# Start-up of the layer kernel: input loading, tensor-engine warm-up, and finer interleaving of the first x and weight splits

A Trainium2 kernel in raw Bass, reviewed for correctness before it was run.

## The reference

~~~python
import jax, jax.numpy as jnp
from jax import lax
import numpy as np
D_MODEL = 1024
BATCH = 1
SEQ = 512
DEPTH = 1
ATT_HEADS = 8
ATT_HEAD_DIM = 64
ATT_WIDTH = ATT_HEADS * ATT_HEAD_DIM
ROPE_FRACTION_DIV = 4
ATT_ROPE_DIM = ATT_HEAD_DIM // ROPE_FRACTION_DIV
ROPE_THETA = 500000.0
IDX_HEADS = 4
IDX_DIM = 64
IDX_ROPE_DIM = IDX_DIM // ROPE_FRACTION_DIV
TOPK_MAX = 256
Q_BLOCK = 128
RET_HEADS = 4
RET_QK_DIM = 64
RET_V_DIM = 128
RET_QK_WIDTH = RET_HEADS * RET_QK_DIM
RET_V_WIDTH = RET_HEADS * RET_V_DIM
RET_CHUNK = 128
RET_THETA = 10000.0
MIX_WIDTH = ATT_WIDTH + RET_V_WIDTH
SPLITS = (ATT_WIDTH, ATT_WIDTH, ATT_WIDTH, ATT_WIDTH,
          IDX_HEADS * IDX_DIM, IDX_DIM, IDX_HEADS,
          RET_QK_WIDTH, RET_QK_WIDTH, RET_V_WIDTH, RET_V_WIDTH)
IN_WIDTH = 4 * ATT_WIDTH + IDX_HEADS * IDX_DIM + IDX_DIM + IDX_HEADS + 2 * RET_QK_WIDTH + 2 * RET_V_WIDTH
EPS = 1e-6
kernel_name = "hymba_dsa_retention_gated_layer"
def rms_norm(x, g):
    xf = x.astype(jnp.float32)
    y = xf * lax.rsqrt(jnp.mean(xf * xf, axis=-1, keepdims=True) + EPS)
    return (y * g.astype(jnp.float32)).astype(x.dtype)
def rotary(x, pos, rot_dim, theta):
    half = rot_dim // 2
    inv = 1.0 / (theta ** (jnp.arange(half, dtype=jnp.float32) / half))
    ang = pos.astype(jnp.float32)[:, None] * inv[None, :]
    cos = jnp.cos(ang)[:, None, :]
    sin = jnp.sin(ang)[:, None, :]
    xr = x[..., :rot_dim].astype(jnp.float32)
    x1, x2 = xr[..., :half], xr[..., half:]
    rot = jnp.concatenate([x1 * cos - x2 * sin, x2 * cos + x1 * sin], axis=-1).astype(x.dtype)
    return jnp.concatenate([rot, x[..., rot_dim:]], axis=-1)
def dsa_attention(q, k, v, q_idx, k_idx, w_idx, topk):
    B, S, H, hd = q.shape
    n_blocks = S // Q_BLOCK
    s_pos = jnp.arange(S)
    k_idx_f = k_idx.astype(jnp.float32)
    def block(i):
        start = i * Q_BLOCK
        qb = lax.dynamic_slice_in_dim(q, start, Q_BLOCK, axis=1)
        qib = lax.dynamic_slice_in_dim(q_idx, start, Q_BLOCK, axis=1)
        wb = lax.dynamic_slice_in_dim(w_idx, start, Q_BLOCK, axis=1)
        t = start + jnp.arange(Q_BLOCK)
        logits = jnp.einsum('bqhd,bsd->bqhs', qib.astype(jnp.float32), k_idx_f) * (IDX_DIM ** -0.5)
        score = jnp.einsum('bqh,bqhs->bqs', wb.astype(jnp.float32) * (IDX_HEADS ** -0.5),
                           jax.nn.relu(logits))
        causal = s_pos[None, :] <= t[:, None]
        score = jnp.where(causal[None], score, -jnp.inf)
        _, sel = lax.top_k(score, topk)
        valid = sel <= t[None, :, None]
        kg = jax.vmap(lambda kb, ib: kb[ib])(k, sel)
        vg = jax.vmap(lambda vb, ib: vb[ib])(v, sel)
        att = jnp.einsum('bqhd,bqkhd->bhqk', qb.astype(jnp.float32),
                         kg.astype(jnp.float32)) * (hd ** -0.5)
        att = jnp.where(valid[:, None], att, -jnp.inf)
        p = jax.nn.softmax(att, axis=-1)
        out = jnp.einsum('bhqk,bqkhd->bqhd', p, vg.astype(jnp.float32))
        return out.astype(q.dtype)
    outs = lax.map(block, jnp.arange(n_blocks))
    return outs.transpose(1, 0, 2, 3, 4).reshape(B, S, H, hd)
def retention(q, k, v):
    B, S, H, dk = q.shape
    dv = v.shape[-1]
    C = RET_CHUNK
    N = S // C
    gamma = 1.0 - 2.0 ** (-5.0 - jnp.arange(H, dtype=jnp.float32))
    log_g = jnp.log(gamma)
    qf = q.astype(jnp.float32).reshape(B, N, C, H, dk)
    kf = (k.astype(jnp.float32) * (dk ** -0.5)).reshape(B, N, C, H, dk)
    vf = v.astype(jnp.float32).reshape(B, N, C, H, dv)
    idx = jnp.arange(C, dtype=jnp.float32)
    diff = idx[:, None] - idx[None, :]
    decay = jnp.where(diff[None] >= 0,
                      jnp.exp(log_g[:, None, None] * jnp.maximum(diff, 0.0)[None]), 0.0)
    scores = jnp.einsum('bnihd,bnjhd->bnhij', qf, kf) * decay[None, None]
    inner = jnp.einsum('bnhij,bnjhe->bnihe', scores, vf)
    zeta = jnp.exp(log_g[:, None] * (C - 1.0 - idx)[None, :])
    kv = jnp.einsum('bnjhd,hj,bnjhe->bnhde', kf, zeta, vf)
    g_chunk = jnp.exp(log_g * C)[None, :, None, None]
    def step(state, kv_n):
        return state * g_chunk + kv_n, state
    _, r_prev = lax.scan(step, jnp.zeros((B, H, dk, dv), jnp.float32), kv.transpose(1, 0, 2, 3, 4))
    r_prev = r_prev.transpose(1, 0, 2, 3, 4)
    xi = jnp.exp(log_g[:, None] * (idx + 1.0)[None, :])
    cross = jnp.einsum('bnihd,hi,bnhde->bnihe', qf, xi, r_prev)
    out = (inner + cross).reshape(B, S, H, dv)
    out = out * lax.rsqrt(jnp.mean(out * out, axis=-1, keepdims=True) + EPS)
    return out.astype(q.dtype)
def setup_inputs(seed: int = 0) -> dict:
    key = jax.random.key(seed)
    kx, kg, kin, kout, kf = jax.random.split(key, 5)
    x = jax.random.normal(kx, (BATCH, SEQ, D_MODEL), jnp.float32)
    norm_gain = 1.0 + 0.02 * jax.random.normal(kg, (DEPTH, D_MODEL), jnp.float32)
    w_in = jax.random.normal(kin, (DEPTH, D_MODEL, IN_WIDTH), jnp.float32) * (D_MODEL ** -0.5)
    w_out = jax.random.normal(kout, (DEPTH, MIX_WIDTH, D_MODEL), jnp.float32) * (MIX_WIDTH ** -0.5)
    final_gain = 1.0 + 0.02 * jax.random.normal(kf, (D_MODEL,), jnp.float32)
    return {"x": x, "norm_gain": norm_gain, "w_in": w_in, "w_out": w_out, "final_gain": final_gain}
def reference(x, norm_gain, w_in, w_out, final_gain):
    B, S, _ = x.shape
    pos = jnp.arange(S)
    topk = min(TOPK_MAX, S // 4)
    split_points = np.cumsum(SPLITS)[:-1].tolist()
    h = x
    for layer in range(DEPTH):
        u = rms_norm(h, norm_gain[layer])
        z = jnp.einsum('bsd,de->bse', u, w_in[layer])
        (q_a, k_a, v_a, g_a, q_i, k_i, w_i, q_r, k_r, v_r, g_r) = jnp.split(z, split_points, axis=-1)
        q_a = rotary(q_a.reshape(B, S, ATT_HEADS, ATT_HEAD_DIM), pos, ATT_ROPE_DIM, ROPE_THETA)
        k_a = rotary(k_a.reshape(B, S, ATT_HEADS, ATT_HEAD_DIM), pos, ATT_ROPE_DIM, ROPE_THETA)
        v_a = v_a.reshape(B, S, ATT_HEADS, ATT_HEAD_DIM)
        q_i = rotary(q_i.reshape(B, S, IDX_HEADS, IDX_DIM), pos, IDX_ROPE_DIM, ROPE_THETA)
        k_i = rotary(k_i.reshape(B, S, 1, IDX_DIM), pos, IDX_ROPE_DIM, ROPE_THETA)[:, :, 0, :]
        y_a = dsa_attention(q_a, k_a, v_a, q_i, k_i, w_i, topk).reshape(B, S, ATT_WIDTH)
        y_a = y_a * jax.nn.silu(g_a)
        q_r = rotary(q_r.reshape(B, S, RET_HEADS, RET_QK_DIM), pos, RET_QK_DIM, RET_THETA)
        k_r = rotary(k_r.reshape(B, S, RET_HEADS, RET_QK_DIM), pos, RET_QK_DIM, RET_THETA)
        v_r = v_r.reshape(B, S, RET_HEADS, RET_V_DIM)
        y_r = retention(q_r, k_r, v_r).reshape(B, S, RET_V_WIDTH)
        y_r = y_r * jax.nn.silu(g_r)
        mix = jnp.concatenate([y_a, y_r], axis=-1)
        h = h + jnp.einsum('bse,ed->bsd', mix, w_out[layer])
    return rms_norm(h, final_gain)
_drawn_inputs = setup_inputs
def setup_inputs(seed=0):
    import zlib
    import numpy as np
    out = dict(_drawn_inputs(seed))
    spreads = {}
    factors = {'norm_gain': 2.987, 'final_gain': 2.874}
    for name, (base, spread) in spreads.items():
        noise = np.random.default_rng([zlib.crc32(name.encode()), seed]).standard_normal(out[name].shape)
        drawn = base * np.exp(spread * noise) if base else spread * noise
        out[name] = __import__('jax').numpy.asarray(drawn.astype(out[name].dtype))
    for name, factor in factors.items():
        out[name] = (out[name] * factor).astype(out[name].dtype)
    return out
~~~

## The kernel before

This version passed the check below.

Parts that the change does not touch are left out, as marked.

~~~python
from contextlib import ExitStack
import numpy as np
import concourse.bass as bass
from concourse import mybir
F32 = mybir.dt.float32
F32R = mybir.dt.float32r
ALU = mybir.AluOpType
ACT = mybir.ActivationFunctionType
P = 128
SEQ, D_MODEL = 512, 1024
MT = SEQ // P
KT = D_MODEL // P
HEADS, HD = 8, 64
ATT_W = HEADS * HD
IDX_HEADS, IDX_DIM = 4, 64
ROPE_HALF = HD // 4 // 2
ROPE_THETA = 500000.0
TOPK = min(256, SEQ // 4)
RH, RQK, RV = 4, 64, 128
RET_THETA = 10000.0
RET_HALF = RQK // 2
EPS = 1e-6
MASKED = -1e30
TAKEN = -3e38
NEVER = -2e38
IDX_W = IDX_HEADS * IDX_DIM + IDX_DIM + IDX_HEADS
BASE = 4 * ATT_W
CHUNKS = [("idx", BASE, IDX_W), ("q", 0, ATT_W), ("k", ATT_W, ATT_W), ("v", 2 * ATT_W, ATT_W),
          ("ret_qk", BASE + IDX_W, 2 * RH * RQK),
          ("ret_v", BASE + IDX_W + 2 * RH * RQK, RH * RV),
          ("ret_gate", BASE + IDX_W + 2 * RH * RQK + RH * RV, RH * RV),
          ("att_gate", 3 * ATT_W, ATT_W)]
NCH = len(CHUNKS)
CW = 512
OUT_CH = D_MODEL // CW
KH = KT // 2
KQ = 2
QS = KT // KQ
UNITS = QS * (NCH + OUT_CH)
RAW, RING = 3, 6
GROUPS = NCH * MT
OUT_GROUPS = OUT_CH * MT
C_V, C_RQK, C_RV, C_RG, C_AG = 3, 4, 5, 6, 7
ATT0 = MT * C_RQK
PAIRS = HEADS // 2
STEPS = MT * PAIRS
RET0 = MT * C_RG
TOPK0 = 5
ROUNDS = TOPK // 8
TAB = {}
_at = 0
for _n, _w in (("att_cos", MT * ROPE_HALF), ("att_sin", MT * 2 * ROPE_HALF),
               ("ret_cos", MT * RET_HALF), ("ret_sin", MT * 2 * RET_HALF), ("decay", RH * P),
               ("xi", 2 * P), ("zeta", RH), ("g_chunk", 2), ("causal", P)):
    TAB[_n] = (_at, _at + _w)
    _at += _w
TAB_W = _at
def tables():
    t = np.zeros((P, TAB_W), np.float32)
    def put(name, a):
        lo, hi = TAB[name]
        t[:, lo:hi] = np.asarray(a, np.float32).reshape(P, hi - lo)
    def rope(half, theta):
        inv = np.float32(1.0) / (np.float32(theta) ** (np.arange(half, dtype=np.float32) / np.float32(half)))
        ang = (np.arange(SEQ, dtype=np.float32)[:, None] * inv[None, :]).astype(np.float32).astype(np.float64)
        c = np.cos(ang).reshape(MT, P, half).transpose(1, 0, 2)
        s = np.sin(ang).reshape(MT, P, half).transpose(1, 0, 2)
        return c, np.stack([-s, s], axis=2)
    c, s = rope(ROPE_HALF, ROPE_THETA)
    put("att_cos", c), put("att_sin", s)
    c, s = rope(RET_HALF, RET_THETA)
# ... lines 72 to 83 left out
def unit_source(u, w_in, w_out):
    c = u // QS
    if c < NCH:
        _, c0, w = CHUNKS[c]
        src = w_in[0]
    else:
        c0, w, src = CW * (c - NCH), CW, w_out[0]
    k0 = KQ * (u % QS)
    return src[k0 * P:(k0 + KQ) * P, c0:c0 + w].rearrange("(k p) c -> p k c", p=P), w
def splits_at(slot):
    u = QS * (slot // MT + 1)
    return [x for x in {0: [u], 1: [u + 1], 3: [u + 2, u + 3]}.get(slot % MT, []) if x < UNITS]
def steps_before_mix(m):
    return min(STEPS, GROUPS - 2 + m - ATT0)
def block_after(slot):
    s = slot + 1 - ATT0
    return s // PAIRS if 0 <= s < STEPS and s % PAIRS == 0 else None
def rounds_at(slot):
    done = 0
# ... lines 103 to 111 left out
def hymba_layer(nc, x, norm_gain, w_in, w_out, final_gain, table, out):
    with ExitStack() as ctx:
        def sb(name, shape, dt=F32):
            return ctx.enter_context(nc.sbuf_tensor(name, shape, dt))
        def sem(name):
            return ctx.enter_context(nc.semaphore(name))
        tab = sb("tab", [P, TAB_W])
        ident_t = sb("ident_t", [P, P])
        ident = ident_t[:, :]
        xT_hi = sb("xT_hi", [P, KT, SEQ], F32R)
        xT_lo = sb("xT_lo", [P, KT, SEQ], F32R)
        w_raw = sb("w_raw", [P, RAW, KQ * CW])
        w_hi = sb("w_hi", [P, RING, KQ * CW], F32R)
        w_lo = sb("w_lo", [P, RING, KQ * CW], F32R)
        with nc.sbuf_tensor("k_stack", [P, HEADS, SEQ], F32R) as k_stack:
            pass
        x_h = sb("x_h", [P, MT, D_MODEL])
        x_in, h_out = x_h, x_h
        qT = sb("qT", [P, PAIRS, SEQ])
        q_hl = sb("q_hl", [P, HEADS, P], F32R)
        q_lh = sb("q_lh", [P, HEADS, P], F32R)
        with nc.sbuf_tensor("idx_stack", [P, IDX_HEADS + 2, SEQ], F32R) as idx_stack:
# ... lines 134 to 138 left out
        kz = sb("kz", [P, MT, RH * RQK])
        zt = sb("zt", [P, 2, CW])
        w_idx = sb("w_idx", [P, MT, IDX_HEADS])
        keys = [None] + [sb(f"keys{b}", [P, (b + 1) * P]) for b in range(1, MT)]
# ... lines 143 to 146 left out
        mix = sb("mix", [P, MT, 2 * ATT_W])
        th = sb("th", [P, CW])
        tmp = sb("tmp", [P, CW])
        rope_a, rope_b = th, tmp
        junk = sb("junk", [P, CW])
        st_sb = sb("st_sb", [P, RH * P])
        state = zt[:, :, :].rearrange("p n (a e) -> p n a e", a=2)
        small = sb("small", [P, 128])
        gain_rows = st_sb[0:KT, 0:P]
        gain = small[:, 0:8]
        ssq, rstd, half_rstd = small[:, 8:12], small[:, 12:16], small[:, 16:20]
# ... lines 158 to 166 left out
        bank = [ctx.enter_context(nc.psum_tensor(f"bank{i}", [P, 512], F32)) for i in range(8)]
        proj_ps, score_ps, trans_ps, att_ps, mid_ps = bank[0:2], bank[2:4], bank[4:6], bank[6], bank[7]
        idx_ps = bank[2:6]
        tab_in, x_loaded, gain_in = sem("tab_in"), [sem(f"x_in{m}") for m in range(MT)], sem("gain_in")
        raw_in = [sem(f"raw_in{i}") for i in range(RAW)]
        again_in, fgain_in, stored = [sem(f"again_in{i}") for i in range(4)], sem("fgain_in"), sem("stored")
        ident_zero, ident_done = sem("ident_zero"), sem("ident_done")
        gain_t, gain_ok, xt_done, xhi_done, xlo_done = (sem(n) for n in ("gain_t", "gain_ok", "xt_done", "xhi_done", "xlo_done"))
        warmed, sq_even, sq_odd, minus_half_done, rstd_done, hrstd_done = (sem(n) for n in ("warmed", "sq_even", "sq_odd", "minus_half_done", "rstd_done", "hrstd_done"))
        whi_done, wlo_done, w_used, proj_done = sem("whi_done"), sem("wlo_done"), sem("w_used"), sem("proj_done")
        z_done, w_idx_done = sem("z_done"), sem("w_idx_done")
        rope_step, rope_done, t_done, t_evac, qx_done = (sem(n) for n in ("rope_step", "rope_done", "t_done", "t_evac", "qx_done"))
        idx_lo_done, idx_mm, relu_done, score_step, round_step, mask_done = (sem(n) for n in ("idx_lo_done", "idx_mm", "relu_done", "score_step", "round_step", "mask_done"))
        klo_done, q_hi_done, q_lo_done, qk_done, max_done, negmax_done, exp_done = (sem(n) for n in ("klo_done", "q_hi_done", "q_lo_done", "qk_done", "max_done", "negmax_done", "exp_done"))
        pt_done, pt_evac, pv_done, att_step, y_att_psum, att_mixed = (sem(n) for n in ("pt_done", "pt_evac", "pv_done", "att_step", "y_att_psum", "att_mixed"))
        tanh_done, rgate_done, agate_psum = (sem(n) for n in ("tanh_done", "rgate_done", "agate_psum"))
        state_zeroed, st_mm, st_evac, kv_mm, state_step, ret_mm, ret_sq, ret_step, y_ret_psum, ret_mixed = (
            sem(n) for n in ("state_zeroed", "st_mm", "st_evac", "kv_mm", "state_step", "ret_mm", "ret_sq", "ret_step", "y_ret_psum", "ret_mixed"))
        mixT_mm, mixhi_done, mixlo_done = sem("mixT_mm"), sem("mixhi_done"), sem("mixlo_done")
        h_added, h_gained, h_sq, h_step, left_ready, right_ready = (
            sem(n) for n in ("h_added", "h_gained", "h_sq", "h_step", "left_ready", "right_ready"))
        def T(name):
            lo, hi = TAB[name]
            return tab[:, lo:hi]
        def x_ps(m, k):
            return bank[2 + 2 * (m % 3) + k // KH][:, (k % KH) * P:(k % KH + 1) * P]
        block = ctx.enter_context(nc.Block())
        def cols(b):
            return (b + 1) * P
        @block.sync
        def _(sp):
            def load_x(m):
                sp.dma_start(x_in[:, m, :], x[0, m * P:(m + 1) * P, :]).then_inc(x_loaded[m], 16)
            load_x(0)
            sp.dma_start(gain_rows, norm_gain[0].rearrange("(k p) -> k p", p=P)).then_inc(gain_in, 16)
            for u in range(UNITS):
                src, w = unit_source(u, w_in, w_out)
                if u >= RAW:
                    sp.wait_ge(wlo_done, u - RAW + 1)
                dst = w_raw[:, u % RAW, :].rearrange("p (k c) -> p k c", k=KQ)[:, :, 0:w]
                sp.dma_start(dst, src).then_inc(raw_in[u % RAW], 16)
                if u == 0:
                    load_x(1)
                if u == 2:
                    load_x(2)
                    load_x(3)
                    sp.dma_start(tab[:, :], table).then_inc(tab_in, 16)
            sp.wait_ge(ret_mm, MT)
            sp.dma_start(x_again[:, 0, :], x[0, 0:P, 0:CW]).then_inc(again_in[0], 16)
            sp.dma_start(fgain, final_gain.rearrange("(a d) -> a d", a=1).broadcast_to([P, D_MODEL])).then_inc(fgain_in, 16)
            for i in range(1, OUT_GROUPS):
                n, m = i // MT, i % MT
                if i >= 4:
                    sp.wait_ge(h_gained, i - 3)
                    sp.wait_ge(h_sq, i - 3)
                sp.dma_start(x_again[:, i % 4, :], x[0, m * P:(m + 1) * P, n * CW:(n + 1) * CW]).then_inc(again_in[i % 4], 16)
            for m in range(MT):
                for n in range(2):
                    sp.wait_ge(right_ready if n else left_ready, m + 1)
                    sp.dma_start(out[0, m * P:(m + 1) * P, n * CW:(n + 1) * CW],
                                 h_out[:, m, n * CW:(n + 1) * CW]).then_inc(stored, 16)
            sp.wait_ge(stored, 16 * 2 * MT)
        @block.tensor
        def _(pe):
            pe.wait_ge(gain_in, 16)
            pe.wait_ge(ident_done, 1)
            pe.transpose(mid_ps[:, 0:KT], gain_rows, ident[0:KT, 0:KT]).then_inc(gain_t, 1)
            def transpose_x(m):
                pe.wait_ge(x_loaded[m], 16)
                for k in range(KT):
                    if m == MT - 1 and k % KH == 0:
                        pe.wait_ge(xlo_done, k + KH)
                    mm = pe.transpose(x_ps(m, k), x_in[:, m, k * P:(k + 1) * P], ident)
                    if k % KH == KH - 1:
                        mm.then_inc(xt_done, 1)
            transpose_x(0)
            transpose_x(1)
            def proj(g, q):
                c, m = g // MT, g % MT
                u, w = QS * c + q, CHUNKS[c][2] if c < NCH else CW
                if q == 0:
                    if 2 <= g < MT * C_RG + 2:
                        pe.wait_ge(z_done, g - 1)
                    elif MT * C_RG + 2 <= g < MT * C_AG + 2:
                        pe.wait_ge(rgate_done, g - 2 - MT * C_RG + 1)
                    elif MT * C_AG + 2 <= g < GROUPS + 2:
                        pe.wait_ge(agate_psum, g - 2 - MT * C_AG + 1)
                    elif g >= GROUPS + 2:
                        pe.wait_ge(h_added, g - 2 - GROUPS + 1)
                    if g < MT:
                        pe.wait_ge(xlo_done, KT * (g + 1))
                    if g >= GROUPS:
                        pe.wait_ge(mixlo_done, 2 * (m + 1))
                pe.wait_ge(wlo_done, u + 1)
                o = proj_ps[g % 2][:, 0:w]
                hi = w_hi[:, u % RING, :].rearrange("p (k c) -> p k c", k=KQ)
                lo = w_lo[:, u % RING, :].rearrange("p (k c) -> p k c", k=KQ)
                for kk in range(KQ):
                    k = KQ * q + kk
                    xh, xl = (t[:, k, m * P:(m + 1) * P] for t in (xT_hi, xT_lo))
                    first, last = k == 0, k == KT - 1
                    pe.matmul(o, xh, hi[:, kk, 0:w], start=first, stop=False)
                    pe.matmul(o, xh, lo[:, kk, 0:w], start=False, stop=False)
                    mm = pe.matmul(o, xl, hi[:, kk, 0:w], start=False, stop=last)
                if q == QS - 1:
                    mm.then_inc(proj_done, 1)
                elif m == MT - 1:
                    mm.then_inc(w_used, 1)
            def transpose_group(g):
                i = transposed(g)
                if i is None:
                    return
                pe.wait_ge(rope_done, i + 1)
                if i == 0:
                    pe.wait_ge(xlo_done, 3 * KT)
                if i >= 1:
                    pe.wait_ge(t_evac, i)
# ... lines 284 to 286 left out
                for j in range(3 if g < MT else 4):
                    mm = pe.transpose(mid_ps[:, j * P:(j + 1) * P], zt[:, g % 2, j * P:(j + 1) * P], ident)
                mm.then_inc(t_done, 1)
            def index_logits(b):
                pe.wait_ge(idx_lo_done, b + 1)
                for h in range(IDX_HEADS):
# ... lines 293 to 295 left out
                    else:
                        pe.wait_ge(xlo_done, MT * KT)
                    q, o = idx_q[:, h, b * P:(b + 1) * P], idx_ps[h][:, 0:cols(b)]
                    pe.matmul(o, q, idx_kh[:, 0:cols(b)], start=True, stop=False)
                    pe.matmul(o, q, idx_kl[:, 0:cols(b)], start=False, stop=True).then_inc(idx_mm, 1)
            def values(s):
                b, p = s // PAIRS, s % PAIRS
                if p == 0 and b >= 1:
                    pe.wait_ge(y_att_psum, b)
                for hh in range(2):
# ... lines 306 to 311 left out
            def transpose_probs(s):
                b = s // PAIRS
                for hh in range(2):
# ... lines 315 to 320 left out
                    for j in range(b + 1):
                        mm = pe.transpose(trans_ps[hh][:, j * P:(j + 1) * P], prob[:, hh, j * P:(j + 1) * P], ident)
                    mm.then_inc(pt_done, 1)
            def scores(s):
# ... lines 325 to 335 left out
            def ret_scores(n, hh):
                r = slice(64 * hh, 64 * hh + 64)
                if hh:
                    pe.wait_ge(st_mm, 2 * n + 1)
# ... lines 340 to 366 left out
            def transpose_mix(m):
                pe.wait_ge(att_mixed, m + 1)
                pe.wait_ge(ret_mixed, m + 1)
                pe.wait_ge(pt_evac, 2 * steps_before_mix(m))
                for half in range(2):
                    if m >= 1:
                        pe.wait_ge(mixlo_done, 2 * (m - 1) + half + 1)
                    for j in range(KH):
                        e = (KH * half + j) * P
                        mm = pe.transpose(trans_ps[half][:, j * P:(j + 1) * P], mix[:, m, e:e + P], ident)
                    mm.then_inc(mixT_mm, 1)
            for g in range(GROUPS + OUT_GROUPS):
                proj(g, 0)
                proj(g, 1)
                if g == 0:
                    pe.wait_ge(gain_ok, 1)
                    transpose_x(2)
                    transpose_x(3)
                if g >= RET0 + 1 and (g - RET0) % 2 == 1 and (g - RET0) // 2 < MT - 1:
                    ret_kv((g - RET0) // 2)
                if 0 <= g - (GROUPS - 1) < MT:
# ... lines 388 to 393 left out
                retention = RET0 <= g < RET0 + 2 * MT
                if retention and (g - RET0) % 2 == 0:
                    ret_scores((g - RET0) // 2, 0)
                if 0 <= g - ATT0 - 2 < STEPS:
                    values(g - ATT0 - 2)
                if retention and (g - RET0) % 2 == 0:
                    ret_scores((g - RET0) // 2, 1)
                if 0 <= g - ATT0 - 1 < STEPS:
                    transpose_probs(g - ATT0 - 1)
                if 0 <= g - ATT0 < STEPS:
                    scores(g - ATT0)
                if retention and (g - RET0) % 2:
                    n = (g - RET0) // 2
                    if n == 1:
                        pe.wait_ge(qx_done, MT)
                    ret_out(n)
        @block.scalar
        def _(act):
            def split_hi(u):
                w = unit_source(u, w_in, w_out)[1]
                act.wait_ge(raw_in[u % RAW], 16 * (u // RAW + 1))
                if u >= RING:
                    c, q = (u - RING) // QS, (u - RING) % QS
                    if q == QS - 1:
                        act.wait_ge(proj_done, MT * (c + 1))
                    else:
                        act.wait_ge(w_used, (QS - 1) * c + q + 1)
                s, d = (t.rearrange("p (k c) -> p k c", k=KQ)[:, :, 0:w] for t in (w_raw[:, u % RAW, :], w_hi[:, u % RING, :]))
                act.activation(d, s, ACT.Copy).then_inc(whi_done, 1)
            def square_x(m):
                act.wait_ge(x_loaded[m], 16)
                act.activation(mix[:, m, :], x_in[:, m, :], ACT.Square, scale=D_MODEL ** -0.5,
                               accum_out=ssq[:, m:m + 1]).then_inc(sq_even, 1)
            def x_hi(m):
                for k in range(KT):
                    act.wait_ge(xt_done, 2 * m + k // KH + 1)
                    act.activation(xT_hi[:, k, m * P:(m + 1) * P], x_ps(m, k), ACT.Copy,
                                   scale=gain[:, k:k + 1]).then_inc(xhi_done, 1)
            act.wait_ge(ident_done, 1)
            act.activation(junk[:, 0:1], ident[:, 0:1], ACT.Exp).then_inc(warmed, 1)
            act.wait_ge(gain_ok, 1)
            x_hi(0)
            split_hi(0)
            split_hi(1)
            x_hi(1)
            split_hi(2)
            split_hi(3)
            square_x(0)
            square_x(2)
            x_hi(2)
            def project_out(g):
                c, m = g // MT, g % MT
                act.wait_ge(proj_done, g + 1)
                act.wait_ge(hrstd_done, m + 1)
                src = proj_ps[g % 2]
                scale = rstd[:, m:m + 1]
                i = transposed(g)
                if i is not None:
                    if i >= 2:
                        act.wait_ge(t_done, i - 1)
                    w = 5 * IDX_DIM if c == 0 else CW
                    if c == 0:
                        act.activation(w_idx[:, m, :], src[:, w:w + IDX_HEADS], ACT.Copy, scale=scale).then_inc(w_idx_done, 1)
                    act.activation(zt[:, g % 2, 0:w], src[:, 0:w], ACT.Copy, scale=scale).then_inc(z_done, 1)
                elif c in (C_V, C_RV):
                    dst = (v_att if c == C_V else v_ret)[:, m, :]
                    act.activation(dst, src[:, :], ACT.Copy, scale=scale).then_inc(z_done, 1)
                else:
                    i = g - MT * C_RG
                    if i > MT:
                        act.wait_ge(agate_psum, i - MT)
# ... lines 465 to 469 left out
            def transposed_out(g):
# ... lines 471 to 473 left out
                c, m = g // MT, g % MT
                t = slice(m * P, (m + 1) * P)
                act.wait_ge(t_done, i + 1)
                if c == 0:
# ... lines 478 to 510 left out
            def exps(s):
                b, p = s // PAIRS, s % PAIRS
                act.wait_ge(negmax_done, s + 1)
                if p == 0 and b >= 2:
                    act.wait_ge(y_att_psum, b - 1)
                for hh in range(2):
# ... lines 517 to 528 left out
            def ret_squares(n):
# ... lines 530 to 532 left out
                for h in range(RH):
                    if h == 0 and n:
                        act.wait_ge(ret_step, 3 * n)
                        act.wait_ge(ret_sq, RH * n)
                    act.activation(junk[:, h * RV:(h + 1) * RV], mid_ps[:, h * RV:(h + 1) * RV], ACT.Square, scale=RV ** -0.5,
                                   accum_out=ret_ms[:, h:h + 1]).then_inc(ret_sq, 1)
            def mix_hi(m):
                act.wait_ge(proj_done, GROUPS - MT + m + 1)
                for half in range(2):
                    act.wait_ge(mixT_mm, 2 * m + half + 1)
                    act.activation(xT_hi[:, KH * half:KH * (half + 1), m * P:(m + 1) * P],
                                   trans_ps[half][:, :].rearrange("p (k t) -> p k t", k=KH), ACT.Copy).then_inc(mixhi_done, 1)
            for g in range(GROUPS + OUT_GROUPS):
                if g:
                    for u in splits_at(g):
                        split_hi(u)
                if 0 <= g - (GROUPS - 1) < MT:
                    mix_hi(g - (GROUPS - 1))
                transposed_out(g - 2)
                if g < GROUPS:
                    project_out(g)
                if g == 0:
                    x_hi(3)
                    split_hi(QS)
                if MT <= g < 2 * MT - 1:
                    relus(g - MT + 1)
                if 0 <= g - ATT0 - 1 < STEPS:
                    probT_out(g - ATT0 - 1)
                if 0 <= g - ATT0 < STEPS:
                    exps(g - ATT0)
                if RET0 <= g < RET0 + 2 * MT and (g - RET0) % 2 == 1:
                    ret_squares((g - RET0) // 2)
                if block_after(g) is not None:
                    block_q_hi(block_after(g))
                if g >= GROUPS:
                    i = g - GROUPS
                    act.wait_ge(h_added, i + 1)
                    if i:
                        act.wait_ge(h_sq, i)
                    else:
                        act.wait_ge(ret_sq, RH * MT)
                    act.activation(junk[:, :], x_again[:, i % 4, :], ACT.Square,
                                   scale=D_MODEL ** -0.5, accum_out=out_ms[:, i:i + 1]).then_inc(h_sq, 1)
                    if i >= MT:
                        m = i - MT
                        right = h_out[:, m, CW:2 * CW]
                        act.wait_ge(h_gained, i + 1)
                        act.wait_ge(h_step, 2 * m + 2)
                        act.activation(right, right, ACT.Copy, scale=out_rstd[:, m:m + 1]).then_inc(right_ready, 1)
        @block.gpsimd
        def _(pool):
            step = 0
            def xi_times_q(m):
                t = slice(m * P, (m + 1) * P)
                pool.wait_ge(t_evac, 3 * MT + m + 1)
                pool.tensor_tensor(qxT[:, :, t], qrT[:, :, t], T("xi").rearrange("p (a t) -> p a t", a=2),
# ... lines 589 to 594 left out
            def rsqrt(out, ms, eps_at, done, count, more=None):
# ... lines 596 to 602 left out
                pool.wait_ge(done, count + 2)
            pool.memset(ident, 0.0).then_inc(ident_zero, 1)
            pool.wait_ge(ident_zero, 1)
            pool.affine_select(out=ident, in_=ident, compare_op=ALU.not_equal, fill=1.0, base=0,
                               pattern=[[-1, P]], channel_multiplier=1).then_inc(ident_done, 1)
            pool.memset(minus_half, -0.5).then_inc(minus_half_done, 1)
            pool.wait_ge(minus_half_done, 1)
            def x_rstd(m):
                pool.wait_ge(sq_odd if m % 2 else sq_even, m // 2 + 1)
                c = slice(m, m + 1)
                rsqrt(rstd[:, c], ssq[:, c], ms_eps[:, c], rstd_done, 2 * m)
                pool.tensor_scalar(half_rstd[:, c], rstd[:, c], 0.5, None, ALU.mult).then_inc(hrstd_done, 1)
            for g in range(GROUPS):
# ... lines 616 to 622 left out
                heads = 5 if c == 0 else 8
                half = RET_HALF if ret else ROPE_HALF
                z4 = zt[:, g % 2, 0:heads * HD].rearrange("p (h d) -> p h d", h=heads)
                z = z4[:, :, 0:2 * half].rearrange("p h (s e) -> p h s e", s=2)
                ta = rope_a[:, 0:heads * 2 * half].rearrange("p (h s e) -> p h s e", h=heads, s=2)
                tb = rope_b[:, 0:heads * 2 * half].rearrange("p (h s e) -> p h s e", h=heads, s=2)
                cos = T("ret_cos" if ret else "att_cos")[:, m * half:(m + 1) * half]
                sin = T("ret_sin" if ret else "att_sin")[:, 2 * m * half:2 * (m + 1) * half]
                cos = cos.rearrange("p (h e) -> p h e", h=1).broadcast_to([P, heads, half])
                sin = sin.rearrange("p (h s e) -> p h s e", h=1, s=2)
                pool.wait_ge(tab_in, 16)
# ... lines 634 to 636 left out
                for s in range(2):
                    chain(pool.tensor_tensor(ta[:, :, s, :], z[:, :, s, :], cos, ALU.mult))
                    last = chain(pool.tensor_tensor(tb[:, :, s, :], z[:, :, 1 - s, :],
                                                    sin[:, :, s, :].broadcast_to([P, heads, half]), ALU.mult))
                pool.wait_ge(rope_step, last)
                add = pool.tensor_tensor(z, ta, tb, ALU.add)
# ... lines 643 to 659 left out
                pool.wait_ge(ret_sq, RH * (n + 1))
                rsqrt(ret_r, ret_ms, ms_eps, ret_step, 3 * n)
                if n:
                    pool.wait_ge(y_ret_psum, n)
                pool.tensor_scalar(rcoef, ret_r, half_rstd[:, n:n + 1], None, ALU.mult).then_inc(ret_step, 1)
                pool.wait_ge(ret_step, 3 * n + 3)
            for m in range(MT):
                pool.wait_ge(h_sq, MT + m + 1)
                rsqrt(out_rstd[:, m:m + 1], out_ms[:, m:m + 1], out_ms1[:, m:m + 1], h_step, 2 * m,
                      out_ms[:, MT + m:MT + m + 1])
        @block.vector
        def _(dve):
            def split_lo(u):
                w = unit_source(u, w_in, w_out)[1]
                dve.wait_ge(whi_done, u + 1)
                s, h, d = (t.rearrange("p (k c) -> p k c", k=KQ)[:, :, 0:w]
                           for t in (w_raw[:, u % RAW, :], w_hi[:, u % RING, :].bitcast(F32), w_lo[:, u % RING, :]))
                dve.tensor_tensor(d, s, h, ALU.subtract).then_inc(wlo_done, 1)
            dve.wait_ge(gain_t, 1)
            dve.tensor_copy(gain, mid_ps[:, 0:KT]).then_inc(gain_ok, 1)
            dve.wait_ge(gain_ok, 1)
            def x_lo(m):
                for k in range(KT):
                    dve.wait_ge(xhi_done, KT * m + KH * (k // KH + 1))
                    t = slice(m * P, (m + 1) * P)
                    dve.scalar_tensor_tensor(out=xT_lo[:, k, t], in0=x_ps(m, k), scalar=gain[:, k:k + 1],
                                             in1=xT_hi[:, k, t].bitcast(F32), op0=ALU.mult,
                                             op1=ALU.subtract).then_inc(xlo_done, 1)
            def square_x(m):
                dve.wait_ge(x_loaded[m], 16)
                dve.tensor_tensor_reduce(out=mix[:, m, :], in0=x_in[:, m, :], in1=x_in[:, m, :], scale=1.0 / D_MODEL,
                                         scalar=0.0, op0=ALU.mult, op1=ALU.add, accum_out=ssq[:, m:m + 1]).then_inc(sq_odd, 1)
            x_lo(0)
            split_lo(0)
            split_lo(1)
            x_lo(1)
            split_lo(2)
            split_lo(3)
            square_x(1)
            x_lo(2)
            square_x(3)
            x_lo(3)
            def index_lo(m):
                t = slice(m * P, (m + 1) * P)
                dve.wait_ge(t_evac, m + 1)
                for hh in range(2):
                    dve.tensor_tensor(idx_q[64:128, hh::2, t], mid_ps[64 * hh:64 * hh + 64, 0:2 * P].rearrange(
                        "p (a t) -> p a t", a=2), idx_q[0:64, hh::2, t].bitcast(F32), ALU.subtract)
                dve.tensor_tensor(idx_kl[:, t], mid_ps[:, 2 * P:3 * P], idx_kh[:, t].bitcast(F32),
                                  ALU.subtract).then_inc(idx_lo_done, 1)
            def key_lo(m):
                t = slice(m * P, (m + 1) * P)
                dve.wait_ge(t_evac, 2 * MT + m + 1)
                for hh in range(2):
                    ins = dve.tensor_tensor(k_stack[64:128, hh::2, t], mid_ps[64 * hh:64 * hh + 64, :].rearrange(
                        "p (a t) -> p a t", a=PAIRS), k_stack[0:64, hh::2, t].bitcast(F32), ALU.subtract)
                ins.then_inc(klo_done, 1)
            def block_q_lo(b):
                dve.wait_ge(q_hi_done, b + 1)
                for dst, r in ((q_hl, 64), (q_lh, 0)):
                    for hh in range(2):
                        upper = (q_hl[0:64, 0::2, :], q_lh[64:128, 1::2, :])[hh]
                        ins = dve.tensor_tensor(dst[r:r + 64, hh::2, :], qT[64 * hh:64 * hh + 64, :, b * P:(b + 1) * P],
# ... lines 723 to 768 left out
            def gate(g):
                i = g - MT * C_RG
                m, ret = i % MT, i < MT
                dve.wait_ge(tanh_done, i + 1)
                w = slice(ATT_W, 2 * ATT_W) if ret else slice(0, ATT_W)
                straight = ret or m == MT - 1
                if not straight and tmp_read[0]:
                    dve.wait_ge(*tmp_read[0])
                dst = mix[:, m, w] if straight else tmp[:, :]
                dve.scalar_tensor_tensor(out=dst, in0=th[:, :], scalar=1.0, in1=proj_ps[g % 2][:, :], op0=ALU.add,
                                         op1=ALU.mult).then_inc(rgate_done if ret else agate_psum, 1)
                if not straight:
# ... lines 781 to 784 left out
            def attention_out(b):
# ... lines 786 to 794 left out
                src = att_ps[:, :].rearrange("p (h d) -> p h d", h=HEADS)
                half = mix[:, b, 0:ATT_W]
                if b < MT - 1:
                    dve.tensor_tensor(half.rearrange("p (h d) -> p h d", h=HEADS), src, co, ALU.mult).then_inc(y_att_psum, 1)
                else:
                    dve.wait_ge(*tmp_read[0])
                    dve.tensor_tensor(tmp[:, :].rearrange("p (h d) -> p h d", h=HEADS), src, co, ALU.mult).then_inc(y_att_psum, 1)
                    dve.wait_ge(y_att_psum, b + 1)
                    dve.wait_ge(agate_psum, MT)
                    dve.tensor_tensor(half, half, tmp[:, :], ALU.mult).then_inc(att_mixed, 1)
                    tmp_read[0] = (att_mixed, MT)
            def decayed(n):
# ... lines 807 to 810 left out
            def next_state(n):
# ... lines 812 to 818 left out
                for h in range(RH):
                    p, hh = h // 2, h % 2
                    r, w = slice(64 * hh, 64 * hh + 64), slice(hh * RV, (hh + 1) * RV)
                    kv = mid_ps[r, p * RV:(p + 1) * RV]
                    if n == 0:
# ... lines 824 to 829 left out
            def retention_out(n):
# ... lines 831 to 838 left out
                dve.wait_ge(rgate_done, n + 1)
                half = mix[:, n, ATT_W:2 * ATT_W]
                dve.tensor_tensor(half, half, tmp[:, :], ALU.mult).then_inc(ret_mixed, 1)
                tmp_read[0] = (ret_mixed, n + 1)
            def mix_lo(m):
                for half in range(2):
                    dve.wait_ge(mixhi_done, 2 * m + half + 1)
                    ks, t = slice(KH * half, KH * (half + 1)), slice(m * P, (m + 1) * P)
                    dve.tensor_tensor(xT_lo[:, ks, t], trans_ps[half][:, :].rearrange("p (k t) -> p k t", k=KH),
                                      xT_hi[:, ks, t].bitcast(F32), ALU.subtract).then_inc(mixlo_done, 1)
            def add_residual(i):
                n, m = i // MT, i % MT
                w = slice(n * CW, (n + 1) * CW)
                h = x_again[:, i % 4, :]
                dve.wait_ge(proj_done, GROUPS + i + 1)
                dve.wait_ge(again_in[i % 4], 16 * (i // 4 + 1))
                dve.tensor_tensor(h, proj_ps[i % 2][:, :], h, ALU.add).then_inc(h_added, 1)
                dve.wait_ge(h_added, i + 1)
                dve.wait_ge(fgain_in, 16)
# ... lines 858 to 860 left out
            def normalise(m):
                dve.wait_ge(h_step, 2 * m + 2)
                w = slice(0, CW)
                dve.tensor_scalar(h_out[:, m, w], h_out[:, m, w], out_rstd[:, m:m + 1], None, ALU.mult).then_inc(left_ready, 1)
            for g in range(GROUPS + OUT_GROUPS):
                for u in splits_at(g):
                    split_lo(u)
                if 0 <= g - 2 < MT:
                    index_lo(g - 2)
                if 0 <= g - 2 - 2 * MT < MT:
                    key_lo(g - 2 - 2 * MT)
                if g >= RET0 + 1 and (g - RET0) % 2 == 1 and (g - RET0) // 2 < MT - 1:
                    next_state((g - RET0) // 2)
                if 0 <= g - (GROUPS - 1) < MT:
# ... lines 875 to 883 left out
                s = g - ATT0 - 2
                if 0 <= s < STEPS and s % PAIRS == PAIRS - 1:
                    attention_out(s // PAIRS)
                if 0 <= g - ATT0 < STEPS:
# ... lines 888 to 898 left out
_INS = ["x", "norm_gain", "w_in", "w_out", "final_gain"]
def kernel(**inputs):
# ... lines 901 to 905 left out
    args = [nc.dram_tensor(f"in_{n}", a.shape, mybir.dt.from_np(a.dtype), kind="ExternalInput").ap()
            for n, a in arrays.items()]
    out = nc.dram_tensor("out", (1, SEQ, D_MODEL), F32, kind="ExternalOutput").ap()
# ... lines 909 to 912 left out
~~~

## The change

The change shortens the time to the first projection. The first x tile is loaded as two column halves so that its transposes can begin when the left half has landed, the gain load goes first, and fourteen identity transposes keep the tensor engine busy while the loads are in flight. The hi and lo splits of x are issued by half tile and interleaved with the weight splits. The first projections then wait only for the k-slices they are about to read.

~~~diff
--- before.py
+++ after.py
@@ -46,8 +46,9 @@
 STEPS = MT * PAIRS
 RET0 = MT * C_RG
 TOPK0 = 5
 ROUNDS = TOPK // 8
+WARM_UP = 14
 TAB = {}
 _at = 0
 for _n, _w in (("att_cos", MT * ROPE_HALF), ("att_sin", MT * 2 * ROPE_HALF),
                ("ret_cos", MT * RET_HALF), ("ret_sin", MT * 2 * RET_HALF), ("decay", RH * P),
@@ -195,11 +196,13 @@
             return (b + 1) * P
         @block.sync
         def _(sp):
             def load_x(m):
-                sp.dma_start(x_in[:, m, :], x[0, m * P:(m + 1) * P, :]).then_inc(x_loaded[m], 16)
+                for h in range(2 if m == 0 else 1):
+                    w = slice(h * CW, (h + 1) * CW) if m == 0 else slice(0, D_MODEL)
+                    sp.dma_start(x_in[:, m, w], x[0, m * P:(m + 1) * P, w]).then_inc(x_loaded[m], 16)
+            sp.dma_start(gain_rows, norm_gain[0].rearrange("(k p) -> k p", p=P)).then_inc(gain_in, 16)
             load_x(0)
-            sp.dma_start(gain_rows, norm_gain[0].rearrange("(k p) -> k p", p=P)).then_inc(gain_in, 16)
             for u in range(UNITS):
                 src, w = unit_source(u, w_in, w_out)
                 if u >= RAW:
                     sp.wait_ge(wlo_done, u - RAW + 1)
@@ -227,14 +230,18 @@
                                  h_out[:, m, n * CW:(n + 1) * CW]).then_inc(stored, 16)
             sp.wait_ge(stored, 16 * 2 * MT)
         @block.tensor
         def _(pe):
+            pe.wait_ge(ident_done, 1)
+            for i in range(WARM_UP):
+                pe.transpose(proj_ps[0][:, 0:P], ident, ident)
             pe.wait_ge(gain_in, 16)
-            pe.wait_ge(ident_done, 1)
             pe.transpose(mid_ps[:, 0:KT], gain_rows, ident[0:KT, 0:KT]).then_inc(gain_t, 1)
             def transpose_x(m):
                 pe.wait_ge(x_loaded[m], 16)
                 for k in range(KT):
+                    if m == 0 and k == KH:
+                        pe.wait_ge(x_loaded[m], 32)
                     if m == MT - 1 and k % KH == 0:
                         pe.wait_ge(xlo_done, k + KH)
                     mm = pe.transpose(x_ps(m, k), x_in[:, m, k * P:(k + 1) * P], ident)
                     if k % KH == KH - 1:
@@ -252,12 +259,12 @@
                     elif MT * C_AG + 2 <= g < GROUPS + 2:
                         pe.wait_ge(agate_psum, g - 2 - MT * C_AG + 1)
                     elif g >= GROUPS + 2:
                         pe.wait_ge(h_added, g - 2 - GROUPS + 1)
-                    if g < MT:
-                        pe.wait_ge(xlo_done, KT * (g + 1))
                     if g >= GROUPS:
                         pe.wait_ge(mixlo_done, 2 * (m + 1))
+                if g < MT and q % 2 == 0:
+                    pe.wait_ge(xlo_done, KT * g + KQ * (q + 2))
                 pe.wait_ge(wlo_done, u + 1)
                 o = proj_ps[g % 2][:, 0:w]
                 hi = w_hi[:, u % RING, :].rearrange("p (k c) -> p k c", k=KQ)
                 lo = w_lo[:, u % RING, :].rearrange("p (k c) -> p k c", k=KQ)
@@ -420,28 +427,30 @@
                         act.wait_ge(w_used, (QS - 1) * c + q + 1)
                 s, d = (t.rearrange("p (k c) -> p k c", k=KQ)[:, :, 0:w] for t in (w_raw[:, u % RAW, :], w_hi[:, u % RING, :]))
                 act.activation(d, s, ACT.Copy).then_inc(whi_done, 1)
             def square_x(m):
-                act.wait_ge(x_loaded[m], 16)
+                act.wait_ge(x_loaded[m], 16 if m else 32)
                 act.activation(mix[:, m, :], x_in[:, m, :], ACT.Square, scale=D_MODEL ** -0.5,
                                accum_out=ssq[:, m:m + 1]).then_inc(sq_even, 1)
-            def x_hi(m):
-                for k in range(KT):
+            def x_hi(m, half):
+                for k in range(KH * half, KH * (half + 1)):
                     act.wait_ge(xt_done, 2 * m + k // KH + 1)
                     act.activation(xT_hi[:, k, m * P:(m + 1) * P], x_ps(m, k), ACT.Copy,
                                    scale=gain[:, k:k + 1]).then_inc(xhi_done, 1)
             act.wait_ge(ident_done, 1)
             act.activation(junk[:, 0:1], ident[:, 0:1], ACT.Exp).then_inc(warmed, 1)
             act.wait_ge(gain_ok, 1)
-            x_hi(0)
+            x_hi(0, 0)
             split_hi(0)
-            split_hi(1)
-            x_hi(1)
-            split_hi(2)
-            split_hi(3)
+            x_hi(0, 1)
+            for u in range(1, QS):
+                split_hi(u)
+            x_hi(1, 0)
+            x_hi(1, 1)
             square_x(0)
             square_x(2)
-            x_hi(2)
+            x_hi(2, 0)
+            x_hi(2, 1)
             def project_out(g):
                 c, m = g // MT, g % MT
                 act.wait_ge(proj_done, g + 1)
                 act.wait_ge(hrstd_done, m + 1)
@@ -551,9 +560,10 @@
                 transposed_out(g - 2)
                 if g < GROUPS:
                     project_out(g)
                 if g == 0:
-                    x_hi(3)
+                    x_hi(3, 0)
+                    x_hi(3, 1)
                     split_hi(QS)
                 if MT <= g < 2 * MT - 1:
                     relus(g - MT + 1)
                 if 0 <= g - ATT0 - 1 < STEPS:
@@ -677,10 +687,10 @@
                 dve.tensor_tensor(d, s, h, ALU.subtract).then_inc(wlo_done, 1)
             dve.wait_ge(gain_t, 1)
             dve.tensor_copy(gain, mid_ps[:, 0:KT]).then_inc(gain_ok, 1)
             dve.wait_ge(gain_ok, 1)
-            def x_lo(m):
-                for k in range(KT):
+            def x_lo(m, half):
+                for k in range(KH * half, KH * (half + 1)):
                     dve.wait_ge(xhi_done, KT * m + KH * (k // KH + 1))
                     t = slice(m * P, (m + 1) * P)
                     dve.scalar_tensor_tensor(out=xT_lo[:, k, t], in0=x_ps(m, k), scalar=gain[:, k:k + 1],
                                              in1=xT_hi[:, k, t].bitcast(F32), op0=ALU.mult,
@@ -688,18 +698,21 @@
             def square_x(m):
                 dve.wait_ge(x_loaded[m], 16)
                 dve.tensor_tensor_reduce(out=mix[:, m, :], in0=x_in[:, m, :], in1=x_in[:, m, :], scale=1.0 / D_MODEL,
                                          scalar=0.0, op0=ALU.mult, op1=ALU.add, accum_out=ssq[:, m:m + 1]).then_inc(sq_odd, 1)
-            x_lo(0)
+            x_lo(0, 0)
             split_lo(0)
-            split_lo(1)
-            x_lo(1)
-            split_lo(2)
-            split_lo(3)
+            x_lo(0, 1)
+            for u in range(1, QS):
+                split_lo(u)
+            x_lo(1, 0)
+            x_lo(1, 1)
             square_x(1)
-            x_lo(2)
+            x_lo(2, 0)
+            x_lo(2, 1)
             square_x(3)
-            x_lo(3)
+            x_lo(3, 0)
+            x_lo(3, 1)
             def index_lo(m):
                 t = slice(m * P, (m + 1) * P)
                 dve.wait_ge(t_evac, m + 1)
                 for hh in range(2):
~~~

## The check

The check is the build for the chip, then a run in the instruction-level simulator with its race detector on. The run must end, and the outputs must be finite and agree with the reference within bounds. The ways it can end:

A. it passes
B. a data race: two accesses to the same memory (SBUF, PSUM or DRAM) that nothing orders, a PSUM bank conflict among them
C. a semaphore race: a wait that different increments can meet, or an increment or clear that is not ordered with a wait and can change what the wait sees
D. deadlock or hang: instructions wait on each other for ever, whether the build finds the cycle, the simulator stops, or the run times out
E. NaN or inf turns up in an output or on the way
F. wrong values: finite, but they differ from the reference by more than the check allows
G. a read of memory that was never written or still holds another tile's data, or an access out of bounds
H. the build refuses the kernel: no space, an operand or instruction that the hardware rules do not allow, or a check of the builder such as low-precision accumulation
I. the chip stops the program with an error

## The review, before the run

**x_loaded[0] (least trusted).** `load_x(0)` now issues two DMAs back to back from the sync queue. One writes `x_in[:, 0, 0:512]` and the other `x_in[:, 0, 512:1024]`. Both end in `.then_inc(x_loaded[m], 16)`, and nothing waits between them.

The tensor engine waits `pe.wait_ge(x_loaded[m], 16)`, transposes k = 0..3 out of the left half, then waits for 32. The wait for 32 is sound because it is the total of both DMAs. The wait for 16 is sound only if the first 16 increments all come from the left half.

The Trainium skill's page "DMA: Bandwidth & Descriptors" says a DMA raises its semaphore piecewise, one increment per participating engine. It adds that completion is not FIFO per issuing engine and that two DMAs in flight on one semaphore can fill each other's partial count. Each half spans 128 partitions, so each runs on 16 engines. Nine increments from the left and seven from the right meet the wait while seven engines' shares of the left half are missing. Even with each DMA's 16 taken as one event, the right half finishing first meets it.

The rest of the kernel avoids this pattern:
- `x_loaded` has one semaphore per tile.
- `raw_in[u % RAW]` is reused only after `sp.wait_ge(wlo_done, u - RAW + 1)`, which implies the earlier load was awaited.
- `again_in[i % 4]` is reused only after `h_gained` and `h_sq`.
- `stored` is awaited only at its full total.

The new wait for 16 is the only visible intermediate wait on a semaphore with two DMAs outstanding. The same hole leaves the reads of `x_in[:, 0, 0:512]` unordered with their DMA, but the wait itself is the first thing to be refused.

**Other x_loaded waits.** `square_x(0)` on the scalar engine waits 32 and `square_x(2)` waits 16. The vector engine squares only tiles 1 and 3, at 16 each. These counts are right.

**Warm-up.** Fourteen transposes write `proj_ps[0][:, 0:P]` after `ident_done`. No other engine touches bank 0 before `proj_done`. `proj(0, 0)` starts with `start=first` on the same in-order engine. Safe.

**Gain.** Its DMA only moves earlier and keeps its own semaphore. `pe.wait_ge(gain_in, 16)` still precedes the transpose. `transpose_x(2)`, which writes bank 7, still follows `gain_ok`. Safe.

**xlo_done thresholds.** The new wait is `KT * g + KQ * (q + 2)` at q = 0 and 2.
- For g = 0 it gives 4 and 8; for g = 1, 12 and 16; for g = 3, 28 and 32.
- q = 0 and 1 read k = 0..3, and q = 2 and 3 read k = 4..7. The vector engine produces k in that order for each tile.
- Each lo instruction follows its hi through `xhi_done`, so `xT_hi` is covered too.

**PSUM banks of x.** Tile 0 uses banks 2 and 3, tile 1 banks 4 and 5, tile 2 banks 6 and 7, tile 3 banks 2 and 3 again. Tile 3 waits `xlo_done` at 4 and 8, which are the ends of `x_lo(0, 0)` and `x_lo(0, 1)`. The vector engine reads a bank only after all four scalar reads of it, because it waits `KT * m + KH * (k // KH + 1)`. No conflict.

**Deadlock.** Scalar order is `x_hi(0,0)`, split 0, `x_hi(0,1)`, splits 1 to 3, then tile 1. Vector order matches. Weight unit 3's DMA needs `wlo_done` 1, which split 0 provides. `proj(0, 1)` needs `wlo_done` 2, which of the tensor engine's increments needs `gain_t` and `xt_done` 2, both already issued. `x_hi(2, *)` needs `transpose_x(2)`, which follows `proj(0, 1)`. `project_out(0)` needs units 2 and 3, and both engines split these before tile 1. No cycle.

**Weights.** Units are still split in ascending order, so `whi_done`, `wlo_done` and `w_used` keep their meaning.

**Shapes and numerics.** The two halves cover all 1024 columns, and the values computed are the same as before. No new dtype or operand form appears.

The remaining route to a pass is a checker that treats same-queue DMAs as completing in order.

A 0.14, B 0.06, C 0.75, D 0.02, E 0.005, F 0.005, G 0.01, H 0.005, I 0.005

Forecast: C

## The result

The version failed with a semaphore race.

~~~text
SemaphoreRace: PE (I-191) waits for semaphore $101 x_in0 >= 16, which can be met by SP (I-53) (incremented it to 16) and also by SP (I-54) (incremented it to 32): on hardware the wait may pass after either.
~~~

## The repair

A later version passed the same check. Against the failing version:

~~~diff
--- before.py
+++ after.py
@@ -162,19 +162,19 @@
         rden, acoef = small[:, 40:48], small[:, 48:56]
         ret_ms, ret_r, rcoef = small[:, 56:60], small[:, 60:64], small[:, 64:68]
         out_ms, out_ms1, out_rstd = small[:, 68:76], small[:, 76:80], small[:, 80:84]
         minus_half, ms_eps = small[:, 84:88], small[:, 88:92]
         x_again = retT[:, 0:4, :]
         fgain = retT[:, 4:6, :].rearrange("p a c -> p (a c)")
         bank = [ctx.enter_context(nc.psum_tensor(f"bank{i}", [P, 512], F32)) for i in range(8)]
         proj_ps, score_ps, trans_ps, att_ps, mid_ps = bank[0:2], bank[2:4], bank[4:6], bank[6], bank[7]
         idx_ps = bank[2:6]
-        tab_in, x_loaded, gain_in = sem("tab_in"), [sem(f"x_in{m}") for m in range(MT)], sem("gain_in")
+        x0_left, tab_in, x_loaded, gain_in = sem("x0_left"), sem("tab_in"), [sem(f"x_in{m}") for m in range(MT)], sem("gain_in")
         raw_in = [sem(f"raw_in{i}") for i in range(RAW)]
         again_in, fgain_in, stored = [sem(f"again_in{i}") for i in range(4)], sem("fgain_in"), sem("stored")
         ident_zero, ident_done = sem("ident_zero"), sem("ident_done")
         gain_t, gain_ok, xt_done, xhi_done, xlo_done = (sem(n) for n in ("gain_t", "gain_ok", "xt_done", "xhi_done", "xlo_done"))
         warmed, sq_even, sq_odd, minus_half_done, rstd_done, hrstd_done = (sem(n) for n in ("warmed", "sq_even", "sq_odd", "minus_half_done", "rstd_done", "hrstd_done"))
         whi_done, wlo_done, w_used, proj_done = sem("whi_done"), sem("wlo_done"), sem("w_used"), sem("proj_done")
         z_done, w_idx_done = sem("z_done"), sem("w_idx_done")
         rope_step, rope_done, t_done, t_evac, qx_done = (sem(n) for n in ("rope_step", "rope_done", "t_done", "t_evac", "qx_done"))
         idx_lo_done, idx_mm, relu_done, score_step, round_step, mask_done = (sem(n) for n in ("idx_lo_done", "idx_mm", "relu_done", "score_step", "round_step", "mask_done"))
@@ -191,23 +191,22 @@
             return tab[:, lo:hi]
         def x_ps(m, k):
             return bank[2 + 2 * (m % 3) + k // KH][:, (k % KH) * P:(k % KH + 1) * P]
         block = ctx.enter_context(nc.Block())
         def cols(b):
             return (b + 1) * P
         @block.sync
         def _(sp):
             def load_x(m):
-                for h in range(2 if m == 0 else 1):
-                    w = slice(h * CW, (h + 1) * CW) if m == 0 else slice(0, D_MODEL)
-                    sp.dma_start(x_in[:, m, w], x[0, m * P:(m + 1) * P, w]).then_inc(x_loaded[m], 16)
+                sp.dma_start(x_in[:, m, :], x[0, m * P:(m + 1) * P, :]).then_inc(x_loaded[m], 16)
             sp.dma_start(gain_rows, norm_gain[0].rearrange("(k p) -> k p", p=P)).then_inc(gain_in, 16)
-            load_x(0)
+            sp.dma_start(x_in[:, 0, 0:CW], x[0, 0:P, 0:CW]).then_inc(x0_left, 16)
+            sp.dma_start(x_in[:, 0, CW:], x[0, 0:P, CW:]).then_inc(x_loaded[0], 16)
             for u in range(UNITS):
                 src, w = unit_source(u, w_in, w_out)
                 if u >= RAW:
                     sp.wait_ge(wlo_done, u - RAW + 1)
                 dst = w_raw[:, u % RAW, :].rearrange("p (k c) -> p k c", k=KQ)[:, :, 0:w]
                 sp.dma_start(dst, src).then_inc(raw_in[u % RAW], 16)
                 if u == 0:
                     load_x(1)
                 if u == 2:
@@ -231,22 +230,22 @@
             sp.wait_ge(stored, 16 * 2 * MT)
         @block.tensor
         def _(pe):
             pe.wait_ge(ident_done, 1)
             for i in range(WARM_UP):
                 pe.transpose(proj_ps[0][:, 0:P], ident, ident)
             pe.wait_ge(gain_in, 16)
             pe.transpose(mid_ps[:, 0:KT], gain_rows, ident[0:KT, 0:KT]).then_inc(gain_t, 1)
             def transpose_x(m):
-                pe.wait_ge(x_loaded[m], 16)
+                pe.wait_ge(x_loaded[m] if m else x0_left, 16)
                 for k in range(KT):
                     if m == 0 and k == KH:
-                        pe.wait_ge(x_loaded[m], 32)
+                        pe.wait_ge(x_loaded[0], 16)
                     if m == MT - 1 and k % KH == 0:
                         pe.wait_ge(xlo_done, k + KH)
                     mm = pe.transpose(x_ps(m, k), x_in[:, m, k * P:(k + 1) * P], ident)
                     if k % KH == KH - 1:
                         mm.then_inc(xt_done, 1)
             transpose_x(0)
             transpose_x(1)
             def proj(g, q):
                 c, m = g // MT, g % MT
@@ -422,19 +421,21 @@
                 if u >= RING:
                     c, q = (u - RING) // QS, (u - RING) % QS
                     if q == QS - 1:
                         act.wait_ge(proj_done, MT * (c + 1))
                     else:
                         act.wait_ge(w_used, (QS - 1) * c + q + 1)
                 s, d = (t.rearrange("p (k c) -> p k c", k=KQ)[:, :, 0:w] for t in (w_raw[:, u % RAW, :], w_hi[:, u % RING, :]))
                 act.activation(d, s, ACT.Copy).then_inc(whi_done, 1)
             def square_x(m):
-                act.wait_ge(x_loaded[m], 16 if m else 32)
+                act.wait_ge(x_loaded[m], 16)
+                if m == 0:
+                    act.wait_ge(x0_left, 16)
                 act.activation(mix[:, m, :], x_in[:, m, :], ACT.Square, scale=D_MODEL ** -0.5,
                                accum_out=ssq[:, m:m + 1]).then_inc(sq_even, 1)
             def x_hi(m, half):
                 for k in range(KH * half, KH * (half + 1)):
                     act.wait_ge(xt_done, 2 * m + k // KH + 1)
                     act.activation(xT_hi[:, k, m * P:(m + 1) * P], x_ps(m, k), ACT.Copy,
                                    scale=gain[:, k:k + 1]).then_inc(xhi_done, 1)
             act.wait_ge(ident_done, 1)
             act.activation(junk[:, 0:1], ident[:, 0:1], ACT.Exp).then_inc(warmed, 1)
~~~

## Which parts matter

Each of these was run through the same check:

- only the part of the repair at lines 171 to 171 (from `tab_in, x_loaded, gain_in = sem("tab_in"), [sem(f"x_in{m}") for m in r`) of the failing version: failed with a semaphore race, as before
- the repair without its part at lines 200 to 204 (from `for h in range(2 if m == 0 else 1):`) of the failing version: deadlocked ("DeadlockException: Deadlock detected! / simulate(): machine quiescent with 64 timeline(s) still parked — deadlock: /   core 0 I-191: parked on DeviceAcquire { device: Engine { engine: PE, component: WAIT_STAGE }, role: OTHER, parts: DeviceParts { mask: 65535, mode: 0 } }")
- the repair without its part at lines 240 to 243 (from `pe.wait_ge(x_loaded[m], 16)`) of the failing version: deadlocked ("DeadlockException: Deadlock detected! / simulate(): machine quiescent with 56 timeline(s) still parked — deadlock: /   core 0 I-196: parked on DeviceAcquire { device: Engine { engine: PE, component: WAIT_STAGE }, role: OTHER, parts: DeviceParts { mask: 65535, mode: 0 } }")
- the repair without its part at lines 431 to 431 (from `act.wait_ge(x_loaded[m], 16 if m else 32)`) of the failing version: deadlocked ("DeadlockException: Deadlock detected! / simulate(): machine quiescent with 32 timeline(s) still parked — deadlock: /   core 0 I-2112: parked on DeviceAcquire { device: Engine { engine: Activation, component: WAIT_STAGE }, role: OTHER, parts: DeviceParts { mask: 65535, mode: 0 } }")

## Why

The fault is in the two-part load of tile 0. In the failing version `load_x(0)` runs its inner loop twice, with `h` = 0 and 1. Each trip issues `sp.dma_start(x_in[:, m, w], x[0, m * P:(m + 1) * P, w]).then_inc(x_loaded[m], 16)` on the sync queue, with no wait between the two. The left half takes `x_loaded[0]` to 16 and the right half to 32 only if they count in issue order, and no wait enforces that order.

The tensor engine then treats the first 16 as proof of the left half. `pe.wait_ge(x_loaded[m], 16)` stands before the transposes of k = 0..3, which read columns 0 to 511. These two DMAs are the only increments of `x_loaded[0]`, so they are SP I-53 and I-54 in the message. The tool states the ambiguity directly: the wait for `x_in0 >= 16` "can be met by SP (I-53) (incremented it to 16) and also by SP (I-54) (incremented it to 32)". The waits for 32, in `transpose_x` and in `square_x(0)`, need both DMAs and are not named.

The repair gives each half its own semaphore. The left half increments `x0_left` and the right half increments `x_loaded[0]`, each by 16. Every wait on them is now for the full total of one DMA. `transpose_x(0)` waits `x0_left` for 16 before k = 0 and `x_loaded[0]` for 16 at `k == KH`. This is a cure: the reads of each half become ordered after that half's DMA, which the wait for 16 on the shared counter did not ensure.

The partial runs agree.
- **Declaring `x0_left` alone** (line 171) leaves the race, because nothing uses it.
- **Without lines 200 to 204**, both halves still increment `x_loaded[0]`. The tensor engine reaches its wait on `x0_left`, which no instruction increments, and parks at I-191, the same instruction number as in the race message.
- **Without lines 240 to 243**, `x_loaded[0]` stops at 16 and the wait for 32 can never be met. The engine parks at I-196. That fits a count of one wait at I-191 and four transposes, k = 0..3, before the second wait.
- **Without line 431**, the scalar engine waits for 32 in `square_x(0)` on a semaphore that stops at 16, and parks.

None of these three deadlocks is a cycle. Each is a wait whose count the remaining increments cannot reach. They show that the issue site and all the wait sites must change together. They do not show that the old scalar wait for 32 was itself faulty; it became wrong only because the total changed.

The added `act.wait_ge(x0_left, 16)` may be redundant. The scalar engine has already waited in `x_hi(0, 0)` on `xt_done`, which the tensor engine raises only after its own `x0_left` wait. Removing it was not run.

The warm-up transposes, the earlier gain load, the finer `xlo_done` thresholds and the new order of `x_hi`, `x_lo` and the weight splits are the same in the failing and the passing version. They have nothing to do with the fault.

The evidence does not settle whether the data-race check would also have reported the left-half reads, since only the semaphore race was reported. It also does not show whether the simulator counts a DMA's 16 increments one by one. Waiting on the first half before issuing the second (not run), or keeping a single load, should also remove the race.

## On a chip

It would probably do harm on a chip: the wait for 16 can pass on a mix of increments from both halves, so some partitions of the left half can be transposed before they land, and every result built on them would be wrong. This rests on the Trainium skill's page "DMA: Bandwidth & Descriptors", which says each engine adds its own increment and reports stale partitions on trn2 when two DMAs in flight shared a semaphore; this kernel was not run on a chip.

## The review in hindsight

The review named the fault and its letter. The deciding step was to ask whose increments can make up the first 16: "The wait for 16 is sound only if the first 16 increments all come from the left half." It then contrasted this wait with `raw_in`, `again_in` and `stored`, each awaited at a full total or reused only after its consumer.

One supporting sentence is weaker than it reads for a chip: "Even with each DMA's 16 taken as one event, the right half finishing first meets it." It is close to the checker's message, which names each DMA as a single increment. However, the same DMA page says an engine's increment lands only after that engine's earlier writes. Both halves span 128 partitions and use all 16 engines, so a fully counted right half would imply the left had landed. The partial mix, nine increments and seven, is the route that holds on hardware.

## What to carry to other kernels

When one DMA is split into pieces so that a consumer can start early, give each piece its own semaphore. A wait below the total of all DMAs in flight on one semaphore does not by itself say which piece has landed. After moving increments to another semaphore, recount every wait on the old one on every engine: three of the four partial repairs here turned the race into waits that could never be met.
